# A change to a kernel

A Trainium2 kernel in raw Bass. Each change is traced through the code before it is run; then its result is given, and at the end why.

## The inputs

From the reference program:

~~~python
D_MODEL = 1024
BATCH = 1
SEQ = 256
DEPTH = 1
N_HEADS = 8
QK_NOPE_DIM = 64
QK_ROPE_DIM = 32
V_HEAD_DIM = 64
Q_LORA_RANK = 384
KV_LORA_RANK = 256
ROPE_BASE = 10000.0
Q_BLOCK = 128
QK_DIM = QK_NOPE_DIM + QK_ROPE_DIM
ATTN_WIDTH = N_HEADS * V_HEAD_DIM
CONV_CHANNELS = 512
CONV_KERNEL = 31
N_GROUPS = 4
EXPERTS_PER_GROUP = 8
TOP_K_IN_GROUP = 2
D_EXPERT = 128
EPS = 1e-6
SPLIT_POINTS = tuple(int(v) for v in np.cumsum([Q_LORA_RANK, KV_LORA_RANK, QK_ROPE_DIM, 2 * CONV_CHANNELS]))
IN_COLS = Q_LORA_RANK + KV_LORA_RANK + QK_ROPE_DIM + 2 * CONV_CHANNELS + 2 * D_MODEL
DEPTH_2 = 2
CHUNK = 64
N_MIXERS = 2
GDN_QK_HEADS = 8
GDN_V_HEADS = 16
GDN_HEAD_DIM = 128
GDN_QK_WIDTH = GDN_QK_HEADS * GDN_HEAD_DIM
GDN_V_WIDTH = GDN_V_HEADS * GDN_HEAD_DIM
GDN_CONV_CH = 2 * GDN_QK_WIDTH + GDN_V_WIDTH
GDN_IN_WIDTH = GDN_CONV_CH + GDN_V_WIDTH + 2 * GDN_V_HEADS
CONV_WIDTH = 4
FOX_HEADS = 16
FOX_HEAD_DIM = 64
FOX_WIDTH = FOX_HEADS * FOX_HEAD_DIM
def setup_inputs(seed=0):
    out = dict(first_inputs(seed))
    for name, value in second_inputs(seed + 1).items():
        if name != "x":
            out[name + "_2"] = value
    return out
def setup_inputs(seed=0):
    import zlib
    import numpy as np
    out = dict(_drawn_inputs(seed))
    spreads = {}
    factors = {'ada_b': 3.096,
     'norm1_g': 8.0,
     'norm2_g': 5.966,
     'q_norm_g': 8.0,
     'kv_norm_g': 8.0,
     'conv_b': 8.0,
     'conv_ln_g': 8.0,
     'conv_ln_b': 8.0,
     'router_group_b': 8.0,
     'router_expert_b': 8.0,
     'final_norm_g': 2.706,
     'ada_b_2': 3.192,
     'a_norm_w_2': 3.118,
     'b_qn_w_2': 8.0,
     'b_kn_w_2': 8.0,
     'b_f_bias_2': 27.64}
    for name, (base, spread) in spreads.items():
        noise = np.random.default_rng([zlib.crc32(name.encode()), seed]).standard_normal(out[name].shape)
        drawn = base * np.exp(spread * noise) if base else spread * noise
        out[name] = __import__('jax').numpy.asarray(drawn.astype(out[name].dtype))
    for name, factor in factors.items():
        out[name] = (out[name] * factor).astype(out[name].dtype)
    return out
~~~

## The kernel

This version passes the check below. Parts that the changes do not touch are left out, as marked.

~~~python
from contextlib import ExitStack
import numpy as np
import concourse.bass as bass
from concourse import mybir
F32 = mybir.dt.float32
F32R = mybir.dt.float32r
I32 = mybir.dt.int32
ALU = mybir.AluOpType
ACT = mybir.ActivationFunctionType
AXX = mybir.AxisListType.X
T = 256
# ... lines 12 to 21 stand in the diff
BLOCKS = ("eye", "big", "m0", "m1", "m2", "m3", "m4", "m5", "m0T")
CIDX = {n: i * 128 for i, n in enumerate(CONSTS)}
# ... lines 24 to 43 left out
def chunks():
    out = []
    def add(name, src, rows, *cols):
        out.append((name, src, rows, cols))
    def ada(a, b):
# ... lines 49 to 55 left out
    def halves(name, src, c0, c1, rows=D, n=256):
        for x, c in (("a", c0), ("b", c1)):
            add(name + x, src, (0, rows), (c, c + n))
# ... lines 59 to 73 left out
    for n, src, rows, c in (("wo", "w_o_attn", 512, 0), ("wco", "w_conv_out", 512, 0), ("wout0", "w_out", D, 0), ("wout1", "w_out", D, 512)):
# ... lines 75 to 77 left out
        if n == "wout1":
            ada(7, 9)
        add(n + "a", src, (0, rows), (c, c + w))
        add(n + "b", src, (0, rows), (c + w, c + 2 * w))
    ada(9, 10)
# ... lines 83 to 90 stand in the diff
                add(f"ada{j}" + "ab"[x], "ada_w", part[0], (512 * j, 512 * j + 512))
            else:
                add(f"ada2_{j // 6 - 2}_{j % 6}" + "ab"[x], f"ada_w_2.{j // 6 - 2}", *part)
# ... lines 94 to 116 left out
    return out
def sizes():
# ... lines 119 to 125 stand in the diff
        at += 128 * n
    return out, at
class Sig:
# ... lines 129 to 132 left out
    def up(self, key):
        self.done += 1
        assert self.place[key] == self.done, (key, self.done)
        return self.sem
    def at(self, key):
# ... lines 138 to 141 left out
    def wait_ge(self, sig, key):
        v = sig.at(key)
        if self.past.get(sig.sem.name, 0) < v:
            self.past[sig.sem.name] = v
            self.e.wait_ge(sig.sem, v)
# ... lines 147 to 153 left out
    for _ in gen:
# ... lines 155 to 160 left out
    for _ in main:
# ... lines 162 to 180 left out
                break
ORDER = [c[0] for c in chunks()]
# ... lines 183 to 195 stand in the diff
    return out
# ... lines 197 to 213 stand in the diff
for _name, _k in (("g_mx", 1), ("g_d", 4), ("g_e", 4), ("g_s", 1), ("g_v", 1), ("g_oh", 4), ("g_ix", 4), ("g_mi", 1), ("pr", 32),
                  ("es", 8), ("e_mx", 1), ("e_d", 8), ("e_e", 8), ("e_s", 1), ("e_r", 1), ("pp", 8), ("v1", 1), ("o1", 8),
# ... lines 216 to 230 left out
G4, H2, K8 = range(4), range(2), range(8)
def build_program(nc, ins, out):
    ctx = ExitStack()
    with ctx:
        def sb(name, shape, dt=F32):
            return ctx.enter_context(nc.sbuf_tensor(name, shape, dt))
        def sig(name, events, by=1):
            return Sig(ctx.enter_context(nc.semaphore(name)), list(events), by)
# ... lines 239 to 249 left out
        tmpb = sb("tmpb", [128, 512])
# ... lines 251 to 257 stand in the diff
        xH2 = sb("xH2", [128, 8, T], F32R)
        xL2 = sb("xL2", [128, 8, T], F32R)
        wH2 = sb("wH2", [128, 2, 2048], F32R)
        wL2 = sb("wL2", [128, 2, 2048], F32R)
        with ExitStack() as part:
            def sb1(name, shape, dt=F32):
                return part.enter_context(nc.sbuf_tensor(name, shape, dt))
            A = sb1("arena", [128, 17408])
            St = sb1("St", [128, 4, 4, 128])
            vnw = sb1("vnw", [128, 2, 4, 128])
            Ein = sb1("Ein", [128, 4, 2, 128])
# ... lines 269 to 285 stand in the diff
            return cst[0:p, CIDX[name]:CIDX[name] + n]
# ... lines 287 to 290 left out
        def halves(a):
            return a.rearrange("p (q n) -> p q n", q=2)
        def fours(a):
            return a.rearrange("p (i n) -> p i n", i=4)
        def raw(name, kt=1):
            return ring[:, SPOT[name][0]:SPOT[name][1]].rearrange("p (k n) -> p k n", k=kt)
# ... lines 297 to 305 left out
        gat = A[:, 10872:14968].rearrange("p (k t) -> p k t", k=16)
        oT1 = A[:, 14968:15992].rearrange("p (k t) -> p k t", k=4)
        m1k = A[:, 0:512].rearrange("p (k t) -> p k t", k=2)
        yc = A[:, 3584:5632].rearrange("p (k t) -> p k t", k=8)
# ... lines 310 to 327 left out
        rowi = small[:, 600:608].bitcast(I32)
# ... lines 329 to 355 left out
        fx, fm, cum = s3(0), s3(1), s3(2)
        ncT = small[0:16, 320:576]
# ... lines 358 to 373 left out
        def loaded(name):
            if name[:2] == "ov":
                return l_over[int(name[2:]) % 4]
            return l_slot[ORDER.index(name) % NLOAD]
# ... lines 378 to 383 left out
        ada_acc = sig("ada_acc", [(j, k) for j in range(2, 24) for k in K8])
# ... lines 385 to 388 left out
        mod_d = sig("mod_d", [(u, i) for u in G4 for i in range((4, 2, 3, 2)[u])])
# ... lines 390 to 396 stand in the diff
        def lo_of(name, q):
            return lo_d if by_dve(name, q) else lo_p
# ... lines 399 to 414 left out
        at_qk, at_t, at_pv = sig("at_qk", K8), sig("at_t", K8), sig("at_pv", K8)
        at_max = sig("at_max", [(h, n) for h in K8 for n in range(3)])
        at_nrm = sig("at_nrm", [(h, n) for h in K8 for n in range(3)])
# ... lines 418 to 444 stand in the diff
        pj_t = sig("pj_t", [(*t, i) for t in TILES if t[1] != "z" for i in range(3)])
# ... lines 446 to 473 left out
        cs_a = sig("cs_a", [(g, q, n) for g in G4 for q in H2 for n in range(3)])
        PG = [("ao", g) for g in G4] + [("bo", g) for g in H2]
# ... lines 476 to 482 stand in the diff
        fp_h = sig("fp_h", [(g, n) for g in G4 for n in ("q", "z")])
# ... lines 484 to 490 left out
        def routed(name):
            at, k = ROUTE[name]
            a = small[:, at:at + 2 * k]
# ... lines 494 to 504 stand in the diff
                return lat_p, x
# ... lines 506 to 514 left out
        def freed_by(name):
            if name[:3] == "ada":
                j = int(name[3:-1]) if name[3] != "2" or name[4] != "_" else 12 + 6 * int(name[5]) + int(name[7])
# ... lines 518 to 530 stand in the diff
                while self.n < 4 * SPLIT.index(name) + 4:
                    self.go()
# ... lines 533 to 539 stand in the diff
                split.need(base + "a")
                for _ in range(4):
# ... lines 542 to 555 left out
        def tensor_program(e):
            pe = e.e
            freed = {b: () for b in range(8)}
            def bank(b):
                for s, key in freed[b]:
                    e.wait_ge(s, key)
                return banks[b]
            def until(b, *events):
                freed[b] = events
            def mm(o, l, r, start=True, stop=True):
                return pe.matmul(o, l, r, start=start, stop=stop, skip_group_check=True)
# ... lines 567 to 577 left out
            def parts(name, kt):
                i = SPLIT.index(name) % 2
                return (wH2[:, i, :].rearrange("p (k n) -> p k n", k=kt), wL2[:, i, :].rearrange("p (k n) -> p k n", k=kt))
            cols = []
# ... lines 582 to 609 left out
            def ada(j):
# ... lines 611 to 627 left out
            def linear3(base, u, done, keys, use, free, first=False):
                if first:
                    wh, wl = parts(base + "a", 8)
# ... lines 631 to 643 left out
                for j in range(2 if first else 0, 4):
                    name = base + "ab"[j // 2]
                    wh, wl = parts(name, 8)
# ... lines 647 to 657 left out
            def conv_in(x, n, ks):
                name = f"cv{x}" + "ab"[n]
                wh, wl = parts(name, 4)
# ... lines 661 to 793 left out
            def tiles4(base, at, src, ready):
                for x in range(2):
                    w = raw(base + "ab"[x], 4)
                    e.wait_ge(loaded(base + "ab"[x]), base + "ab"[x])
                    for j in range(4):
# ... lines 799 to 801 left out
                        for k in range(4):
                            for s, key in ready:
                                e.wait_ge(s, key)
                            i = mm(p[:, 256 * (j % 2):256 * (j % 2) + 256], w[:, k, 128 * j:128 * j + 128], src[:, k, :], k == 0, k == 3)
                        i.then_inc(wo_p.up(at + t))
# ... lines 807 to 809 left out
            def w_out():
                for t in range(8):
                    name = f"wout{t // 4}" + "ab"[t // 2 % 2]
                    w = raw(name, 8)
                    e.wait_ge(loaded(name), name)
# ... lines 815 to 823 stand in the diff
                        stat(1, t - 4, 6)
# ... lines 825 to 828 left out
            def route():
                w = raw("rt", 8)
                e.wait_ge(loaded("rt"), "rt")
# ... lines 832 to 854 left out
                mm(p[:, 8:12], C("ones"), oh[:, 1, :], False, True).then_inc(rt_p.up("rank"))
# ... lines 856 to 861 left out
            def gather():
                for k in range(8):
                    p = bank(3 + k % 4)
                    e.wait_ge(pick_d, (3, 1))
                    e.wait_ge(hk_d, (k // 4, 1))
# ... lines 867 to 878 stand in the diff
                e.wait_ge(pick_d, (4, 1))
# ... lines 880 to 882 left out
                i.then_inc(pick_p.up("w"))
                until(7, (rt_d, "ws"))
            def turn_pick(i):
# ... lines 886 to 890 left out
                m.then_inc(pick_p.up(i))
                until(7, (pick_a, i))
# ... lines 893 to 904 stand in the diff
                p = bank(2)
                e.wait_ge(hid_d, u)
# ... lines 907 to 918 stand in the diff
            def scatter(t, i):
# ... lines 920 to 922 left out
                e.wait_ge(pick_a, t // 2)
# ... lines 924 to 929 left out
            def decays():
                w = raw("ba", 8)
                e.wait_ge(loaded("ba"), "ba")
# ... lines 933 to 1148 left out
            def out_proj(name, g, u, last=False):
# ... lines 1150 to 1152 left out
                for n in range(8):
                    wn = f"{name}{g}" + "ab"[n // 4]
                    wh, wl = parts(wn, 4)
# ... lines 1156 to 1170 left out
            def forgets():
                w = raw("ff", 8)
                e.wait_ge(loaded("ff"), "ff")
                p = bank(3)
                for q in range(2):
# ... lines 1176 to 1198 stand in the diff
                wh, wl = parts(name, 8)
                for q in range(2):
                    p = bank(q)
                    r = slice(128 * q, 128 * q + 128)
                    for k in range(8):
                        e.wait_ge(lo_of(name, k // 2), (name, k // 2))
# ... lines 1205 to 1211 left out
                wh, wl = parts(name, 8)
# ... lines 1213 to 1223 left out
            def fox_project(g):
# ... lines 1225 to 1228 left out
                for i in range(2):
# ... lines 1230 to 1233 left out
                    if i == 0:
                        mm(p[:, :], C("blk1"), fsq[g % 2][:, 0:512]).then_inc(fp_p.up((g, "s0")))
                    else:
                        mm(p[:, :], C("blk1"), fsq[g % 2][:, 512:1024]).then_inc(fp_p.up((g, "s1")))
# ... lines 1238 to 1240 left out
            def fox_head(h):
                g, i, n = h // 4, h % 4, h % 2
                X = fqk[g % 2]
# ... lines 1244 to 1250 stand in the diff
                e.wait_ge(fp_h, (g, "q"))
# ... lines 1252 to 1306 left out
            weave(tiles4("wo", 0, oT1, [(at_o, 7)]), (gln, 1), (gad, 0.5))
            each(gln)
            weave(tiles4("wco", 8, cacc, [(cn_a, ("s", 3))]), (gad, 1))
# ... lines 1310 to 1316 left out
            for u in range(42):
# ... lines 1318 to 1325 left out
                if 1 <= u < 41:
# ... lines 1327 to 1333 stand in the diff
            warm(1, 5)
# ... lines 1335 to 1369 left out
        def scalar_program(e):
            act = e.e
            def fn(o, a, func, scale=1.0, bias=0.0):
                return act.activation(o, a, func, scale=scale, bias=bias)
            def cp(o, a, scale=1.0):
                return act.activation(o, a, ACT.Copy, scale=scale)
            def high():
# ... lines 1377 to 1385 stand in the diff
                        cp(wH2[:, n % 2, c], raw(name)[:, 0, c]).then_inc(hi_a.up((name, q)))
# ... lines 1387 to 1398 left out
            def root(u, b):
                e.wait_ge(stat_p, (u, 7))
                fn(rstd[:, 0, :], banks[b][:, 0:256], ACT.Ln, 1.0 / D, epsc).then_inc(root_a.up((u, 0)))
# ... lines 1402 to 1512 left out
            def high_tokens():
                for h in range(2):
                    for q in range(2):
                        e.wait_ge(hk_p, h)
                        cp(hkH[:, q, 512 * h:512 * h + 512], banks[3 + 2 * h + q][:, :]).then_inc(hk_a.up((h, q)))
            def gather():
                e.wait_ge(rt_d, "gd")
                fn(routed("g_e"), routed("g_d"), ACT.Exp).then_inc(xg_a.up("g"))
# ... lines 1521 to 1532 stand in the diff
                cp(flat(pickT[:, 2 * i:2 * i + n, :]), banks[7][:, 0:256 * n]).then_inc(pick_a.up(i))
            def silu_up(u):
                e.wait_ge(up_p, u)
                if u >= 2:
                    e.wait_ge(hid_d, u - 2)
                fn(silu[:, u % 2, :], banks[u % 2][:, 0:128], ACT.Silu).then_inc(sil_a.up(u))
            def turn_hid(u):
                e.wait_ge(tr_p, u)
                if u >= 2:
                    e.wait_ge(dn_p, u - 2)
                cp(hidT[:, u % 2, :], banks[2][:, 0:128]).then_inc(ht_a.up(u))
            def high_y(t):
                e.wait_ge(dn_p, 8 * t + 7)
# ... lines 1546 to 1754 left out
            def high_fox(g):
                for q in range(2):
                    e.wait_ge(fh_o, 8 * g + 4 * q + 3)
                    e.wait_ge(op_p, ("bo", g - 1, 7) if g else ("ao", 3, 7))
# ... lines 1759 to 1772 stand in the diff
                split.need(name)
# ... lines 1774 to 1869 left out
            fn(gat[:, :, :], gat[:, :, :], ACT.Sigmoid).then_inc(gate_a.up(0))
# ... lines 1871 to 1875 left out
            for k in range(8):
# ... lines 1877 to 1886 stand in the diff
                    gather_over(u - 8)
# ... lines 1888 to 1897 left out
            fn(rstd[:, 1, :], rstd[:, 1, :], ACT.Ln, 1.0 / D, epsc).then_inc(root_a.up((2, 2)))
            e.wait_ge(root_a, (2, 2))
            fn(rstd[:, 1, :], rstd[:, 1, :], ACT.Exp, -0.5).then_inc(root_a.up((2, 3)))
# ... lines 1901 to 1936 left out
        def vector_program(e):
# ... lines 1938 to 1940 left out
            def stt(o, a, s, b, op0, op1):
                return dve.scalar_tensor_tensor(o, a, s, b, op0, op1)
            def ts(o, a, s1, op0, s2=None, op1=None):
                return dve.tensor_scalar(o, a, s1, s2, op0) if op1 is None else dve.tensor_scalar(o, a, s1, s2, op0, op1)
            def cp(o, a):
                return dve.tensor_copy(o, a)
            def red(o, a, op):
                return dve.tensor_reduce(o, a, AXX, op)
            def minus(o, x, h):
                return tt(o, x, h.bitcast(F32), ALU.subtract)
# ... lines 1951 to 1965 left out
            def ada(j):
# ... lines 1967 to 2156 left out
            def gated(at):
                for t in range(8):
                    yield
                    if t % 2:
                        e.wait_ge(gate_a, 0)
                        e.wait_ge(wo_p, at + t)
                        p = banks[(t // 2) % 4]
                        for j in (t - 1, t):
                            g = gat[:, at + j, :]
                            tt(g, p[:, 256 * (j % 2):256 * (j % 2) + 256], g, ALU.mult).then_inc(wo_d.up(at + j))
            def add_x(u, n, p, gate, at=None):
                at = 256 * (n % 2) if at is None else at
                stt(xT[:, n, :], p[:, at:at + 256], adaT[:, gate + n:gate + n + 1], xT[:, n, :],
                    ALU.mult, ALU.add).then_inc(x_d.up((u, n)))
            def w_out():
# ... lines 2172 to 2178 stand in the diff
            def low_tokens(h):
                for q in range(2):
                    e.wait_ge(hk_a, (h, q))
                    c = slice(512 * h, 512 * h + 512)
                    minus(hkL[:, q, c], banks[3 + 2 * h + q][:, :], hkH[:, q, c]).then_inc(hk_d.up((h, q)))
            def route():
# ... lines 2185 to 2273 left out
                after("rows")
# ... lines 2275 to 2280 stand in the diff
            def gated_up(u):
# ... lines 2282 to 2285 left out
                stt(hid[:, u % 2, :], silu[:, u % 2, :], wsl[:, u:u + 1], banks[u % 2][:, 128:256], ALU.mult, ALU.mult).then_inc(hid_d.up(u))
            def low_y(t):
                for j in range(2):
# ... lines 2289 to 2291 left out
                    minus(ysL[:, 512 * j:512 * j + 512], banks[3 + 2 * (t % 2) + j][:, :], ysH[:, 512 * j:512 * j + 512]).then_inc(y_d.up((t, j)))
# ... lines 2293 to 2506 left out
            def out_proj(name, g, u, gate, last=False):
                for n in range(8):
# ... lines 2509 to 2516 left out
                    else:
                        e.wait_ge(*((oa_d, (name, g - 1, n)) if g else (x_d, ("s" if u == 3 else u - 1, n))))
                        stt(xT[:, n, :], banks[n % 2][:, 0:256], adaT[:, gate + n:gate + n + 1], xT[:, n, :],
                            ALU.mult, ALU.add).then_inc(oa_d.up((name, g, n)))
# ... lines 2521 to 2537 stand in the diff
                name = f"fvz{g}a"
                split.need(name)
# ... lines 2540 to 2651 left out
            e.wait_ge(norm_h, (0, 7))
            e.wait_ge(at_o, 7)
            for k in range(8):
                stt(hT[:, k, :], xT[:, k, :], modA[:, k:k + 1], rstd[:, 0, :], ALU.mult, ALU.mult).then_inc(norm_d.up((1, k, "y")))
# ... lines 2656 to 2669 stand in the diff
                if 2 <= u and (u - 2) % 8 == 7:
# ... lines 2671 to 2728 left out
        def gpsimd_program(e):
            pool = e.e
            def minus(o, x, h):
                return pool.tensor_tensor(o, x, h.bitcast(F32), ALU.subtract)
# ... lines 2733 to 2741 left out
            def normed(u, shift):
                for k in range(8):
                    e.wait_ge(norm_d, (u, 7 if u else k, "l"))
                    pool.tensor_scalar(hT[:, k, :], hT[:, k, :], shift(k), None, ALU.add).then_inc(norm_h.up((u, k)))
# ... lines 2746 to 2754 left out
            def load_over(j):
                name = f"ov{j}"
# ... lines 2757 to 2762 stand in the diff
            last = [None]
            def finish():
                t, last[0] = last[0], None
                if t:
# ... lines 2767 to 2770 left out
                    if n == "z":
                        if g >= 2:
                            e.wait_ge(cs_d, (g - 2, "o1"))
                        elif g == 1:
                            e.wait_ge(ada_col, 23)
                        else:
                            e.wait_ge(dec_p, 0)
# ... lines 2778 to 2808 left out
            def back(g):
                def faded(c):
                    at = 32 * (c % 2) + 16 * (c // 2) + 4 * g
# ... lines 2812 to 2877 left out
            for x in range(2):
                if x:
                    split.need("cv1b")
                for k in range(4 * x, 4 * x + 4):
                    e.wait_ge(norm_d, (0, k, "l"))
                    pool.tensor_scalar(hT[:, k, :], hT[:, k, :], adaT[:, k:k + 1], None, ALU.add).then_inc(norm_h.up((0, k)))
# ... lines 2884 to 2890 left out
            each(gx_)
# ... lines 2892 to 2901 stand in the diff
            e.wait_ge(dn_p, 39)
# ... lines 2903 to 2931 left out
        def sync_program(e):
            sp = e.e
            def load(n):
                name = ORDER[n]
# ... lines 2936 to 2941 stand in the diff
                if SPOT[name][1] > FIRST and name not in EARLY:
# ... lines 2943 to 2950 stand in the diff
            sp.dma_start(vec[:, :], ins["vec"]).then_inc(l_vec.up(0), 16)
# ... lines 2952 to 2954 left out
            sp.dma_start(cst[:, 0:256], ins["cst"][:, 0:256]).then_inc(l_cst.up(0), 16)
            sp.dma_start(xT[:, :, :], ins["xT"]).then_inc(l_x.up(0), 16)
            for n in range(3, len(ORDER)):
                load(n)
                if ORDER[n] == "gt0b":
                    sp.dma_start(cst[:, 256:NCONST], ins["cst"][:, 256:NCONST]).then_inc(l_cst2.up(0), 16)
# ... lines 2961 to 2966 left out
        def _(e):
            sync_program(Lane(e))
        @block.tensor
        def _(e):
            tensor_program(Lane(e))
        @block.scalar
        def _(e):
            scalar_program(Lane(e))
        @block.vector
        def _(e):
            vector_program(Lane(e))
        @block.gpsimd
        def _(e):
# ... lines 2980 to 3015 left out
def layout(inputs):
    a = {k: np.asarray(v) for k, v in inputs.items()}
    def cols(x):
# ... lines 3019 to 3048 left out
    exw = np.empty((32, 128, 3072), np.float32)
    for i in range(32):
        g, e = divmod(i, 8)
        up = np.concatenate([tiled(a["expert_w_gate"][0, g, e]), tiled(a["expert_w_up"][0, g, e])], 2)
# ... lines 3053 to 3060 left out
def kernel(**inputs):
# ... lines 3062 to 3065 left out
    ins = {n: nc.dram_tensor(f"in_{n}", x.shape, mybir.dt.from_np(x.dtype), kind="ExternalInput").ap()
# ... lines 3067 to 3072 left out
~~~

## The check

Each version is built for the chip and then run in the instruction-level simulator with its race detector on. The run must end, and the outputs must be finite and agree with the reference within bounds. A version can fail by a data race, a semaphore race, a deadlock, NaN or inf, wrong values, a read of memory that it has not written, or a refusal by the build. The simulator fills memory that was never written with NaN and refuses most reads of bytes that still belong to an earlier tile.

## Change 1, to the kernel above

~~~diff
--- before.py
+++ after.py
@@ -12,10 +12,11 @@
 D = 1024
 EPS = 1e-6
 RING = 20480
-LONG = 26624
+LONG = 28672
+OVER = 37888
 FIRST = 8192
 LATE = 6144
-NLOAD = 8
+NLOAD = 12
 BIG = 1.0e30
 NEG = -3.0e38
 CONSTS = ("ident", "ones", "blkU", "blk1", "triU", "sel0", "sel1", "fox", "perm", "iota")
@@ -83,8 +84,12 @@
     add("rt", "router", (0, D), (0, 36))
     h = 0
     for u in range(40):
-        add(f"ex{u}" if u < 32 else f"ov{u - 32}", "expert", None, (0, 3072))
-        while h < 28 and 10 * h <= 7 * u + 10:
+        if u < 32:
+            add(f"ex{u}", "expert", None, (0, 2048))
+            add(f"dn{u}", "expert", None, (2048, 3072))
+        else:
+            add(f"ov{u - 32}", "expert", None, (0, 3072))
+        while u and h < 28 and 8 * h <= 7 * u + 1:
             j, x = 10 + h // 2, h % 2
             part = (512 * x, 512 * x + 512), (512 * (j % 6), 512 * (j % 6) + 512)
             if j < 12:
@@ -119,7 +124,7 @@
     at, out = 0, {}
     for name, source, rows, cols in chunks():
         if source == "expert":
-            out[name] = (0, 3072)
+            out[name] = (0, cols[0][1] - cols[0][0])
             continue
         n = sum(b - a for a, b in cols) * ((rows[1] - rows[0]) // 128 if rows else 1)
         out[name] = (at, n)
@@ -183,13 +188,23 @@
 PLACE, _TOTAL = sizes()
 WIDE = ORDER[ORDER.index("woa"):ORDER.index("gqk0a")]
 EARLY = ("ada3a", "ada1a", "ada3b", "rt")
-SPLIT = [n for n in ORDER if PLACE[n][1] == 2048 and n[:3] != "ada" and n[0] not in "uw"]
+SPLIT = [n for n in ORDER if n[:2] == "ov" or PLACE[n][1] == 2048 and n[:3] != "ada" and n[0] not in "uw"]
+def expert_spots():
+    four = (0, 3072, RING, RING + 3072)
+    out = {f"ex{u}": four[u % 4] for u in range(32)}
+    out.update((f"dn{u}", four[u % 4] + 2048) for u in range(32))
+    out.update((f"ov{j}", (LONG, LONG + 3072, LONG + 6144, *four, LONG)[j]) for j in range(8))
+    for n in ORDER[ORDER.index("rt"):ORDER.index("ov0")]:
+        if n[:3] == "ada":
+            out[n] = 6144 if n[-1] == "a" else RING + 6144
+    return {**out, "gqk0a": 0, "gqk0b": 6144, "ba": 2048}
+EXPERTS = expert_spots()
 def ring_spots():
     out, at = {}, 0
     for name in ORDER:
         k = PLACE[name][1]
-        at = {"ada3a": RING, "wob": 0, "ada4a": FIRST, "wout0a": 6144, "wout0b": 0, "ada7a": FIRST, "wout1a": 2048, "ada9a": 16384, "rt": RING + 1024, "ex0": 0, "ada1b": 4096, "ov6": LONG - 3072, "ada2_1_5b": 10240, "ov7": RING}.get(name, at)
-        if at + k > (LONG if name in EARLY or "ex4" in out and name in WIDE else RING if name in WIDE else FIRST if "gt3b" not in out else LATE):
+        at = {"ada3a": RING, "wob": 0, "ada4a": FIRST, "wout0a": 6144, "wout0b": 0, "ada7a": FIRST, "wout1a": 2048, "ada9a": 16384, "rt": RING + 1024, "ada1b": 4096, **EXPERTS}.get(name, at)
+        if name not in EXPERTS and at + k > (LONG if name in EARLY else RING if name in WIDE else FIRST if "gt3b" not in out else LATE):
             at = 0
         out[name] = (at, at + k)
         at += k
@@ -197,17 +212,16 @@
 SPOT = ring_spots()
 def before(n):
     lo, hi = SPOT[ORDER[n]]
-    if ORDER[n][:2] == "ov":
-        out = [f"ov{int(ORDER[n][2:]) - 4}"] if int(ORDER[n][2:]) > 3 else []
-    else:
-        out = [m for m in ORDER[n % NLOAD:n:NLOAD] if m[:2] != "ov"][-1:]
+    out = []
     for m in range(n - 1, max(-1, n - 40), -1):
         a, b = SPOT[ORDER[m]]
         if a < hi and lo < b:
             out.append(ORDER[m])
     return out
 def by_dve(name, q):
-    if name[:2] in ("cv", "in") or name[0] in "ab":
+    if name[:2] == "ex":
+        return q == 3 and name != "ex0"
+    if name[:2] in ("cv", "in", "ov") or name[0] in "ab":
         return q % 2 == 1
     return q == 3 and (name[0] == "f" or name[:4] == "gqk0")
 ROUTE, _n = {}, 72
@@ -251,7 +265,7 @@
         tmpc = sb("tmpc", [128, 512])
         sqn = sb("sqn", [128, 512])
         with ExitStack() as part:
-            ring = part.enter_context(nc.sbuf_tensor("ring", [128, LONG], F32))
+            ring = part.enter_context(nc.sbuf_tensor("ring", [128, OVER], F32))
         sb("ring_start", [128, LATE])
         ogH = sb("ogH", [128, 4, T], F32R)
         ogL = sb("ogL", [128, 4, T], F32R)
@@ -269,17 +283,16 @@
             sz = sb1("sz", [128, 4, 256])
         with ExitStack() as part:
             sb1("ring_end", [128, LONG - RING])
-            xg = sb1("xg", [128, 8, 640])
+            xg = sb1("xg", [128, 8, 512])
             hkH = sb1("hkH", [128, 2, D], F32R)
             hkL = sb1("hkL", [128, 2, D], F32R)
             pick = sb1("pick", [128, 2, 640], F32R)
             pickT = sb1("pickT", [128, 5, T], F32R)
             ysH = sb1("ysH", [128, D], F32R)
             ysL = sb1("ysL", [128, D], F32R)
-            silu = sb1("silu", [128, 2, 128])
-            hid = sb1("hid", [128, 2, 128])
-            hidT = sb1("hidT", [128, 2, 128])
             wsl = sb1("wsl", [128, 40])
+        silu, hid = ((tmpb[:, 256 * i:256 * i + 256]).rearrange("p (n t) -> p n t", n=2) for i in range(2))
+        hidT = tmpc[:, 0:256].rearrange("p (n t) -> p n t", n=2)
         accs = [sz[:, 2 * i:2 * i + 2, :].rearrange("p i n -> p (i n)") for i in range(2)]
         banks = [ctx.enter_context(nc.psum_tensor(f"bank{i}", [128, 512], F32)) for i in range(8)]
         def C(name, p=128, n=128):
@@ -390,7 +403,7 @@
         r2_d = sig("r2_d", ["g", 0, 1, 2])
         norm_d = sig("norm_d", [(u, k, n) for u in G4 for k, n in ([(k, "y") for k in K8] if u == 1 else AHEAD if u else sum(HALVES, []))] + [(4, k, "y") for k in K8])
         norm_a = sig("norm_a", [(u, k) for u in G4 for k in K8])
-        norm_h = sig("norm_h", [(u, k) for u in (0, 2, 3) for k in K8])
+        norm_h = sig("norm_h", [(u, k) for u in range(4) for k in K8])
         hi_a = sig("hi_a", [(n, q) for n in SPLIT for q in G4])
         lo_d = sig("lo_d", [(n, q) for n in SPLIT for q in G4 if by_dve(n, q)])
         lo_p = sig("lo_p", [(n, q) for n in SPLIT for q in G4 if not by_dve(n, q)])
@@ -418,27 +431,26 @@
         at_exp = sig("at_exp", [(h, n) for h in K8 for n in H2])
         at_pt, at_o = sig("at_pt", K8), sig("at_o", K8)
         gate_a = sig("gate_a", [0])
-        wo_p, wo_d = sig("wo_p", range(16)), sig("wo_d", range(16))
-        yc_h = sig("yc_h", K8)
+        wo_p, wo_d = sig("wo_p", range(24)), sig("wo_d", range(16))
         cn_p = sig("cn_p", range(2))
         cn_d = sig("cn_d", [("c", n) for n in G4] + [("n", n) for n in G4])
         cn_a = sig("cn_a", [("q", n) for n in G4] + ["ln", "e"] + [("s", n) for n in G4])
-        wu_p = sig("wu_p", K8)
         x_d = sig("x_d", [(u, k) for u in (1, 2, "s", 3, 4) for k in K8])
         oa_d = sig("oa_d", [(n, g, k) for n, g in (("ao", 0), ("ao", 1), ("ao", 2), ("bo", 0)) for k in K8])
         U40 = range(40)
         hk_p = sig("hk_p", H2)
-        hk_a, hk_d = (sig(n, [(h, q) for h in H2 for q in H2]) for n in ("hk_a", "hk_d"))
+        hk_a = sig("hk_a", [(h, q) for h in H2 for q in H2])
+        hk_d = sig("hk_d", [(h, q) for h in H2 for q in H2] + [("g", t, h) for t in range(5) for h in H2])
         rt_p, rt_d = sig("rt_p", ["lg", "rank"]), sig("rt_d", STEPS)
         pick_d = sig("pick_d", [(t, q) for t in range(5) for q in H2])
         pick_p, pick_a = sig("pick_p", ["w", 0, 1, 2, "o0", "o1"]), sig("pick_a", [0, 1, 2, "o0", "o1"])
-        xg_p, xg_a = sig("xg_p", K8), sig("xg_a", ["g", 0, 1, 2, 3, 4, 5, "e", 6, 7])
+        xg_p, xg_a = sig("xg_p", K8), sig("xg_a", ["g", 0, 1, 2, 3, (0, 0), 4, 5, "e", 6, 7, (0, 1)] + [(t, h) for t in range(1, 5) for h in H2])
         up_p, sil_a, hid_d, tr_p, ht_a, dn_p = (sig(n, U40) for n in ("up_p", "sil_a", "hid_d", "tr_p", "ht_a", "dn_p"))
         y_a, y_d = (sig(n, [(t, j) for t in range(5) for j in H2]) for n in ("y_a", "y_d"))
         sc_p = sig("sc_p", [(t, i) for t in range(5) for i in G4])
         xt_d = sig("xt_d", [(t, n) for t in G4 for n in K8])
-        dec_p = sig("dec_p", range(3))
-        dec_d, dec_a = sig("dec_d", range(10)), sig("dec_a", range(7))
+        dec_p = sig("dec_p", range(6))
+        dec_d, dec_a = sig("dec_d", range(14)), sig("dec_a", range(10))
         pj_p = sig("pj_p", TILES)
         pj_a = sig("pj_a", TILES)
         pj_s = sig("pj_s", [(*t, i) for t in TILES for i in range(3)])
@@ -476,7 +488,6 @@
         op_a = sig("op_a", [(*p, q) for p in PG for q in H2])
         op_h = sig("op_h", [(*p, q) for p in PG for q in H2])
         op_p = sig("op_p", [(*p, n) for p in PG for n in K8])
-        fg_p, fg_d, fg_a = sig("fg_p", range(3)), sig("fg_d", range(4)), sig("fg_a", range(3))
         fp_p = sig("fp_p", [(g, n) for g in G4 for n in (0, 1, 2, 3, "v0", "v1", "s0", "s1", "z")])
         fp_a = sig("fp_a", [(g, n) for g in G4 for n in (1, 3, "q0", "l0", "e0", "q1", "l1", "e1", "z", "z1", "z2", "z3")])
         fp_d = sig("fp_d", [(g, n) for g in G4 for n in (0, 2, "v0", "v1", "n0", "n1")])
@@ -494,11 +505,10 @@
             return a if k == 1 else halves(a)
         def ada_name(j):
             return f"ada{j}" if j < 12 else f"ada2_{j // 6 - 2}_{j % 6}"
-        def under_split():
-            names = [n for n in WIDE if SPOT[n][0] < RING and 12288 < SPOT[n][1]]
-            return [freed_by([n for n in names if (n[:3] == "ada") == x][-1])[0] for x in (False, True)]
         def used(name):
             x = 2 * (name[-1] == "b") + 1
+            if name[:2] in ("ex", "ov"):
+                return up_p, int(name[2:]) + 32 * (name[0] == "o")
             if name[:2] == "cv":
                 return cv_p, (int(name[2]), x // 2)
             if name[:2] == "in":
@@ -518,13 +528,15 @@
                 if j < 2:
                     return [(ada_pe, (j, name[-1]))]
                 return [(ada_acc, (j, 7 if name[-1] == "b" else 3))]
+            if name[:2] == "ov":
+                return [(dn_p, 32 + int(name[2:]))]
+            if name[:2] == "dn":
+                return [(dn_p, int(name[2:]))]
             if name in SPLIT:
                 return [(lo_of(name, q), (name, q)) for q in range(4)]
-            if name[:2] in ("ex", "ov"):
-                return [(dn_p, int(name[2:]) + 32 * (name[0] == "o"))]
             x = 4 * (name[-1] == "b") + 3
             return [{"in1": (lat_p, 4), "uq": (qkv_p, ("q", 3)), "ukv": (qkv_p, ("v", 1)), "rt": (rt_p, "lg"), "ba": (dec_p, 0),
-                     "ff": (fg_p, 0), "wo": (wo_p, x), "wco": (wo_p, 8 + x), "wout0": (wu_p, x // 2), "wout1": (wu_p, 4 + x // 2)}
+                     "ff": (dec_p, 3), "wo": (wo_p, x), "wco": (wo_p, 8 + x), "wout0": (wo_p, 16 + x // 2), "wout1": (wo_p, 20 + x // 2)}
                     [name[:-1] if name[0] == "w" else name]]
         class Split(Steps):
             def need(self, name):
@@ -533,7 +545,7 @@
             def ahead(self, name, n):
                 i = SPLIT.index(name) + 1
                 for _ in range(n):
-                    if i < len(SPLIT) and self.n < 4 * i + 4 and SPLIT[i][:4] != "gqk0":
+                    if i < len(SPLIT) and self.n < 4 * i + 4 and SPLIT[i][:2] not in ("ex", "ov") and SPLIT[i][:4] != "gqk0":
                         self.go()
         def beside(split, base, sink, first=False):
             if first:
@@ -815,9 +827,9 @@
                     b = (t // 2) % 4
                     p = bank(b) if t % 2 == 0 else banks[b]
                     for k in range(8):
-                        e.wait_ge(yc_h, k)
+                        e.wait_ge(norm_h, (1, k))
                         i = mm(p[:, 256 * (t % 2):256 * (t % 2) + 256], w[:, k, 128 * (t % 2):128 * (t % 2) + 128], yc[:, k, :], k == 0, k == 7)
-                    i.then_inc(wu_p.up(t))
+                    i.then_inc(wo_p.up(16 + t))
                     if t % 2:
                         until(b, (x_d, (1, t)))
                     elif t >= 4:
@@ -867,12 +879,12 @@
                     gathered(p[:, :], k, 0, 512).then_inc(xg_p.up(k))
                     until(3 + k % 4, (xg_a, k))
             def gather_over(i):
-                p = bank(7)
+                p = bank(2)
                 e.wait_ge(pick_d, (4, 1))
                 for k in range(4):
                     m = gathered(p[:, 128 * k:128 * k + 128], 4 * i + k, 512, 640)
                 m.then_inc(pick_p.up(f"o{i}"))
-                until(7, (pick_a, f"o{i}"))
+                until(2, (pick_a, f"o{i}"))
             def weigh():
                 p = bank(7)
                 e.wait_ge(rt_d, "wf")
@@ -893,12 +905,16 @@
             def expert(u):
                 return f"ex{u}" if u < 32 else f"ov{u - 32}"
             def up(u):
-                t, w = u // 8, raw(expert(u))
-                p = bank(u % 2)
-                e.wait_ge(loaded(expert(u)), expert(u))
+                t, name = u // 8, expert(u)
+                wh, wl = parts(name, 8)
+                p = bank(u % 2)[:, 0:256]
+                c = slice(128 * (t % 2), 128 * (t % 2) + 128)
                 for k in range(8):
-                    e.wait_ge(*((xg_a, k) if t < 4 else (pick_a, "o1")))
-                    i = mm(p[:, 0:256], xg[:, k, 128 * t:128 * t + 128], w[:, 0, 256 * k:256 * k + 256], k == 0, k == 7)
+                    e.wait_ge(lo_of(name, k // 2), (name, k // 2))
+                    e.wait_ge(hk_d, ("g", t, k // 4))
+                    mm(p, xH2[:, k, c], wh[:, k, :], k == 0, False)
+                    mm(p, xH2[:, k, c], wl[:, k, :], False, False)
+                    i = mm(p, xL2[:, k, c], wh[:, k, :], False, k == 7)
                 i.then_inc(up_p.up(u))
                 until(u % 2, (hid_d, u))
             def turn_hid(u):
@@ -907,12 +923,14 @@
                 tr(p[:, 0:128], hid[:, u % 2, :]).then_inc(tr_p.up(u))
                 until(2, (ht_a, u))
             def down(u):
-                t, w = u // 8, raw(expert(u))
+                t, name = u // 8, f"dn{u}" if u < 32 else f"ov{u - 32}"
+                w = raw(name)[:, 0, -1024:]
+                e.wait_ge(loaded(name), name)
                 e.wait_ge(ht_a, u)
                 for j in range(2):
                     b = 3 + 2 * (t % 2) + j
                     p = bank(b) if u % 8 == 0 else banks[b]
-                    i = mm(p[:, :], hidT[:, u % 2, :], w[:, 0, 2048 + 512 * j:2560 + 512 * j], u % 8 == 0, u % 8 == 7)
+                    i = mm(p[:, :], hidT[:, u % 2, :], w[:, 512 * j:512 * j + 512], u % 8 == 0, u % 8 == 7)
                     if u % 8 == 7:
                         until(b, (y_d, (t, j)))
                 i.then_inc(dn_p.up(u))
@@ -1176,23 +1194,23 @@
                     for k in range(8):
                         e.wait_ge(norm_h, (3, k))
                         i = mm(p[:, 16 * q:16 * q + 16], hT[:, k, 128 * q:128 * q + 128], w[:, k, :], k == 0, k == 7)
-                i.then_inc(fg_p.up(0))
-                until(3, (fg_d, 0))
+                i.then_inc(dec_p.up(3))
+                until(3, (dec_d, 10))
                 yield
                 yield
                 p = bank(4)
-                e.wait_ge(fg_d, 2)
+                e.wait_ge(dec_d, 12)
                 mm(p[:, 0:16], C("triU"), fx[:, 0, :])
                 mm(p[:, 16:32], C("triU"), fx[:, 1, :], True, False)
-                mm(p[:, 16:32], C("ones"), fx[:, 0, :], False, True).then_inc(fg_p.up(1))
-                until(4, (fg_d, 3))
+                mm(p[:, 16:32], C("ones"), fx[:, 0, :], False, True).then_inc(dec_p.up(4))
+                until(4, (dec_d, 13))
                 yield
                 p = bank(5)
-                e.wait_ge(fg_d, 3)
+                e.wait_ge(dec_d, 13)
                 for q in range(2):
                     i = tr(p[0:16, 128 * q:128 * q + 128], cum[:, q, :])
-                i.then_inc(fg_p.up(2))
-                until(5, (fg_a, 2))
+                i.then_inc(dec_p.up(5))
+                until(5, (dec_a, 9))
                 yield
             def fox_vz(g):
                 name = f"fvz{g}a"
@@ -1244,7 +1262,7 @@
                 r0 = 64 * (i % 2)
                 qt, kt = X[r0:r0 + 64, i // 2, :], X[r0:r0 + 64, 2 + i // 2, :]
                 p = bank(3)
-                e.wait_ge(fg_a, 2)
+                e.wait_ge(dec_a, 9)
                 mm(p[:, 0:256], C("ident", 16, 128)[:, h:h + 1].broadcast_to([16, 128]), ncT).then_inc(fh_p[0].up(h))
                 until(3, (fh_c, (h, 2)))
                 p = bank(4)
@@ -1327,7 +1345,7 @@
                     turn_hid(u - 1)
                 if 2 <= u:
                     down(u - 2)
-                for _ in range((u + 1) * 7 // 5 - u * 7 // 5):
+                for _ in range((u + 1) * 7 // 4 - u * 7 // 4):
                     next(gad, None)
                 if 11 <= u and (u - 11) % 8 < 4:
                     scatter((u - 11) // 8, (u - 11) % 8)
@@ -1377,9 +1395,8 @@
                 for n, name in enumerate(SPLIT):
                     for q in range(4):
                         e.wait_ge(loaded(name), name)
-                        if name[:4] == "gqk0":
-                            for s, key in under_split():
-                                e.wait_ge(s, key)
+                        if name == "ex0":
+                            e.wait_ge(ada_acc, (9, 7))
                         if n >= 2:
                             e.wait_ge(*used(SPLIT[n - 2]))
                         c = slice(512 * q, 512 * q + 512)
@@ -1521,12 +1538,24 @@
                 for k in range(8):
                     e.wait_ge(xg_p, k)
                     cp(xg[:, k, 0:512], banks[3 + k % 4][:, :]).then_inc(xg_a.up(k))
+                    if k == 3:
+                        group(0, 0)
                     if k == 5:
                         e.wait_ge(rt_d, "ed")
                         fn(routed("e_e"), routed("e_d"), ACT.Exp).then_inc(xg_a.up("e"))
             def gather_over(i):
                 e.wait_ge(pick_p, f"o{i}")
-                cp(xg[:, 4 * i:4 * i + 4, 512:640], fours(banks[7][:, :])).then_inc(pick_a.up(f"o{i}"))
+                e.wait_ge(hk_d, ("g", 0, 1))
+                cp(xg[:, 4 * i:4 * i + 4, 0:128], fours(banks[2][:, :])).then_inc(pick_a.up(f"o{i}"))
+            def group(t, h):
+                if t >= 2:
+                    e.wait_ge(up_p, 8 * t - 9)
+                if t == 4:
+                    e.wait_ge(pick_a, "o1")
+                else:
+                    e.wait_ge(xg_a, 4 * h + 3)
+                s, c = slice(4 * h, 4 * h + 4), 128 * (t % 4)
+                cp(xH2[:, s, 128 * (t % 2):128 * (t % 2) + 128], xg[:, s, c:c + 128]).then_inc(xg_a.up((t, h)))
             def turn_pick(i):
                 e.wait_ge(pick_p, i)
                 n = 2 if i < 2 else 1
@@ -1759,14 +1788,14 @@
                     cp(ogH[:, 2 * q:2 * q + 2, :], fo[:, 4 * g + 2 * q:4 * g + 2 * q + 2, :]).then_inc(op_a.up(("bo", g, q)))
             def forgets():
                 yield
-                e.wait_ge(fg_d, 1)
-                fn(fm, fm, ACT.Exp).then_inc(fg_a.up(0))
-                e.wait_ge(fg_a, 0)
-                fn(fm, fm, ACT.Ln, 1.0, 1.0).then_inc(fg_a.up(1))
-                yield
-                yield
-                e.wait_ge(fg_p, 2)
-                fn(ncT, banks[5][0:16, 0:256], ACT.Copy, -1.0).then_inc(fg_a.up(2))
+                e.wait_ge(dec_d, 11)
+                fn(fm, fm, ACT.Exp).then_inc(dec_a.up(7))
+                e.wait_ge(dec_a, 7)
+                fn(fm, fm, ACT.Ln, 1.0, 1.0).then_inc(dec_a.up(8))
+                yield
+                yield
+                e.wait_ge(dec_p, 5)
+                fn(ncT, banks[5][0:16, 0:256], ACT.Copy, -1.0).then_inc(dec_a.up(9))
                 yield
             def fox_vz(g):
                 name = f"fvz{g}a"
@@ -1877,10 +1906,17 @@
                 e.wait_ge(norm_d, (1, k, "y"))
                 fn(hT[:, k, :], hT[:, k, :], ACT.Identity, bias=adaT[:, 24 + k:25 + k]).then_inc(norm_a.up((1, k)))
             high_tokens()
+            split.need("ex0")
             gather()
+            group(0, 1)
+            split.need("ex1")
             for u in range(42):
                 if u < 40:
                     silu_up(u)
+                if u < 38:
+                    split.need(f"ex{u + 2}" if u < 30 else f"ov{u - 30}")
+                if u % 8 in (2, 3) and u < 32:
+                    group(u // 8 + 1, u % 8 - 2)
                 if 2 <= u < 5:
                     turn_pick(u - 2)
                 if 8 <= u < 10:
@@ -2172,7 +2208,7 @@
                 for t in range(8):
                     yield
                     if t % 2:
-                        e.wait_ge(wu_p, t)
+                        e.wait_ge(wo_p, 16 + t)
                         e.wait_ge(ada_out, 5)
                         add_x(1, t - 1, banks[(t // 2) % 4], 16)
                         add_x(1, t, banks[(t // 2) % 4], 16)
@@ -2275,6 +2311,11 @@
                 ts(v["row"][:, 0, :], rows, v["og"][:, 1:2], ALU.add).then_inc(rt_d.up("row"))
                 after("row")
                 cp(rowi, v["row"][:, 0, :]).then_inc(rt_d.up("rowi"))
+            def group(t, h):
+                e.wait_ge(xg_a, (t, h))
+                s, c = slice(4 * h, 4 * h + 4), 128 * (t % 4)
+                w = slice(128 * (t % 2), 128 * (t % 2) + 128)
+                minus(xL2[:, s, w], xg[:, s, c:c + 128], xH2[:, s, w]).then_inc(hk_d.up(("g", t, h)))
             def weigh():
                 e.wait_ge(pick_p, "w")
                 cp(wsl[:, :], banks[7][:, 0:40]).then_inc(rt_d.up("ws"))
@@ -2521,17 +2562,17 @@
                     yield
             def forgets():
                 yield
-                e.wait_ge(fg_p, 0)
+                e.wait_ge(dec_p, 3)
                 e.wait_ge(op_p, ("ao", 3, 7))
                 tt(fx, halves(banks[3][:, 0:32]), row[:, RIDX["b_f_bias_2"]:RIDX["b_f_bias_2"] + 16].rearrange("p (o n) -> p o n", o=1)
-                   .broadcast_to([128, 2, 16]), ALU.add).then_inc(fg_d.up(0))
-                e.wait_ge(fg_d, 0)
-                stt(fm, fx, -1.0, fx, ALU.mult, ALU.min).then_inc(fg_d.up(1))
-                e.wait_ge(fg_a, 1)
-                stt(fx, fx, 0.0, fm, ALU.min, ALU.subtract).then_inc(fg_d.up(2))
-                yield
-                e.wait_ge(fg_p, 1)
-                cp(cum, halves(banks[4][:, 0:32])).then_inc(fg_d.up(3))
+                   .broadcast_to([128, 2, 16]), ALU.add).then_inc(dec_d.up(10))
+                e.wait_ge(dec_d, 10)
+                stt(fm, fx, -1.0, fx, ALU.mult, ALU.min).then_inc(dec_d.up(11))
+                e.wait_ge(dec_a, 8)
+                stt(fx, fx, 0.0, fm, ALU.min, ALU.subtract).then_inc(dec_d.up(12))
+                yield
+                e.wait_ge(dec_p, 4)
+                cp(cum, halves(banks[4][:, 0:32])).then_inc(dec_d.up(13))
                 yield
                 yield
             def fox_vz(g):
@@ -2656,14 +2697,21 @@
             low_tokens(0)
             route()
             gad = chain(*[ada(j) for j in range(10, 24)])
+            group(0, 0)
+            group(0, 1)
+            split.need("ex1")
             for u in range(42):
                 if u == 1:
                     weigh()
                     gated_up(0)
                 if 1 <= u < 40:
                     gated_up(u)
-                for _ in range((u + 1) * 7 // 5 - u * 7 // 5):
+                for _ in range((u + 1) * 7 // 4 - u * 7 // 4):
                     next(gad, None)
+                if u < 38:
+                    split.need(f"ex{u + 2}" if u < 30 else f"ov{u - 30}")
+                if u % 8 in (2, 3) and u < 32:
+                    group(u // 8 + 1, u % 8 - 2)
                 if u == 30:
                     tt(gain2[:, :], vcol("final_norm_g", 0, 8), vcol("final_norm_g", 0, 8), ALU.mult).then_inc(r2_d.up("g"))
                     modulation(2, 56, 15, vcol("norm_w_2", 0, 8), vcol("final_norm_g", 0, 8))
@@ -2757,6 +2805,12 @@
                 for m in before(ORDER.index(name)):
                     for s, key in freed_by(m):
                         e.wait_ge(s, key)
+                if j > 3:
+                    e.wait_ge(loaded(f"ov{j - 4}"), f"ov{j - 4}")
+                if j < 3:
+                    e.wait_ge(xg_a, (4, 1))
+                    e.wait_ge(hk_d, ("g", 4, 1))
+                    e.wait_ge(pick_p, "o1")
                 pool.indirect_dma_start(raw(name)[:, 0, :], None, ins["exw"], bass.IndirectOffsetOnAxis(ap=rowi[:, j:j + 1], axis=0),
                                         bounds_check=4095, oob_is_err=False
                                         ).then_inc(loaded(name).up(name), 16)
@@ -2892,10 +2946,15 @@
             for j in range(8):
                 e.wait_ge(wo_d, 8 + j)
                 e.wait_ge(cn_d, ("n", 3))
-                pool.tensor_tensor(yc[:, j, :], gat[:, j, :], gat[:, 8 + j, :], ALU.add).then_inc(yc_h.up(j))
-            e.wait_ge(rt_d, "rowi")
-            for j in range(8):
-                load_over(j)
+                pool.tensor_tensor(yc[:, j, :], gat[:, j, :], gat[:, 8 + j, :], ALU.add).then_inc(norm_h.up((1, j)))
+            for u in range(40):
+                split.need(f"ex{u}" if u < 32 else f"ov{u - 32}")
+                e.wait_ge(rt_d, "rowi")
+                if u == 28:
+                    for j in range(3):
+                        load_over(j)
+                if 31 <= u < 36:
+                    load_over(u - 28)
             split.need("gqk0b")
             normed(2, lambda k: adaT[:, 48 + k:49 + k])
             each(project(0))
@@ -2936,6 +2995,8 @@
                 if name[:2] == "ov":
                     return
                 off, k = PLACE[name]
+                for m in [m for m in ORDER[n % NLOAD:n:NLOAD] if m[:2] != "ov"][-1:]:
+                    e.wait_ge(loaded(m), m)
                 for m in before(n):
                     for s, key in freed_by(m):
                         e.wait_ge(s, key)
@@ -2943,8 +3004,9 @@
                     e.wait_ge(gt_p, 15)
                 if SPOT[name][1] > RING and name not in EARLY:
                     e.wait_ge(stat_p, (1, 7))
-                if name[:2] == "ex":
-                    source = ins["exw"][128 * int(name[2:]):128 * int(name[2:]) + 128, :]
+                if name[:2] in ("ex", "dn"):
+                    u, c = int(name[2:]), slice(0, 2048) if name[0] == "e" else slice(2048, 3072)
+                    source = ins["exw"][128 * u:128 * u + 128, c]
                 else:
                     source = ins["wts"][off:off + 128 * k].rearrange("(p n) -> p n", n=k)
                 sp.dma_start(ring[:, SPOT[name][0]:SPOT[name][1]], source).then_inc(loaded(name).up(name), 16)
~~~

### Trace

1. Hunks in order.
- Constants: LONG 28672, OVER 37888, NLOAD 12.
- `chunks`: an expert becomes `ex` (2048) plus `dn` (1024); the ada pacing changes.
- `sizes`, SPLIT, `expert_spots`, `ring_spots`, `before`, `by_dve`: new ring placement and split lists.
- Allocation: ring widened, `xg` cut to 512, `silu`/`hid` put in `tmpb`, `hidT` in `tmpc`.
- Semaphores: `yc_h`→`norm_h`, `wu_p`→`wo_p`, `fg_*`→`dec_*`; `hk_d` and `xg_a` extended.
- `used`/`freed_by`/`ahead`: new entries.
- PE: `up` does three F32R products, `down` reads `dn`, `gather_over` moves to bank 2.
- Scalar, vector, pool: expert splits and `group`; overflow loads at u=28 and 31..35.
- SP: waits the previous load on its slot.

2. Addresses, in floats from the ring start. `ring_start` 6144, `ogH` to 7168, `ogL` to 8192, `xH2` to 10240, `xL2` to 12288, `wH2` to 16384, `wL2` to 20480 = RING. The arena runs 20480..37888 = OVER. St ends at 39936, vnw at 40960, Ein at 41984, `sz` at 43008. Second part: `xg` 28672..32768, `hkH` to 34816, `hkL` to 36864, `pick` to 38144, `pickT` to 39424, `ysH` to 40448, `ysL` to 41472, `wsl` to 41512. Does it reach `sz`, which holds `accs`? 41512 < 41984, so no. The peak stays at 43008, so space is unchanged.

3. Expert spots. `ex`/`dn` fill 0..6144 and 20480..26624; ada halves take 6144..8192 and 26624..28672, ending at LONG. None meets `xH2`..`wL2`. Earlier adas did lie in 8192..20480 (`ada9a` at 16384). Can `ex0` splits overwrite them? High waits `ada_acc, (9, 7)` and the low parts wait on the high part. `group(0, 0)` follows `split.need("ex0")` on scalar, so `xH2` is covered too. `yc` (24064..26112) is guarded by SP's wait on `stat_p (1,7)`.

4. `up`. `parts(name, 8)` gives [128,8,256]; `xH2[:, k, c]` is 128 wide and the output is 256 columns of bank u%2. Slot parity comes from SPLIT order ex0..ex31, ov0..ov7. High of ex{u+2} waits `used(SPLIT[n-2])` = `up_p u`, emitted after `silu_up(u)`. Trips: u=0 gives ex2, u=29 gives ex31, u=30 gives ov0, u=37 gives ov7. Every (name, q) has one low owner through `by_dve`. The writes of `wL2` follow the high copy, which follows `up_p u`.

5. `group`. `xg_a` order is g,0..3,(0,0),4,5,e,6,7,(0,1), which is what `gather` then `group(0,1)` emits; the later ones come at u=2,3,10,11,18,19,26,27. Slot t%2 is reused after `up_p 8t-9`: for t=2 that is 7, for t=4 it is 23, the last `up` of tile t-2. Vector waits `xg_a (t,h)`, so `xL2` inherits the order. PE waits `hk_d ("g",t,k//4)`; for up(8) that was emitted at u=3. `hk_d` needs `low_tokens(1)` before `group`; that call is in left-out lines and its old order still stands.

6. `gather_over` writes `xg` columns 0:128. The readers of tile 0 are scalar's copies and vector's subtraction; `hk_d ("g",0,1)` follows both. Tile 4 reads c = 128*(4%4) = 0 after `pick_a o1`. Bank 2: could PE's turn_hid(7) wait `pick_a o0` while scalar waits on PE? Scalar at u=8 needs only up_p 8 and the ex10 load before `gather_over(0)`. PE's call site lies in the left-out lines 1318–1325; a call under loop 8 ahead of `turn_hid`, matching scalar's, makes no cycle.

7. SP progress. ex10 stands behind dn9, which waits dn_p 5 (PE loop 7), and behind ada half h=8, which needs half 6 consumed. Two `next` calls per half would give 14 calls at u=7: 8*7//4 = 14. Vector calls `next` before its `need`, so it gets there. At vector u=10, call 19 wants half 9, loaded after dn11, which waits dn_p 7, PE loop 9: no cycle. The last half, 27, is loaded after dn31 (216 ≤ 218). The body of `ada` is left out; the old 58 calls for 14 adas fit four each.

8. Overflow loads. Pool at u=28 issues ov0..ov2 over 28672..37888, covering `xg`, `hkH`, `hkL` and 1024 columns of `pick`. Are the readers done? `xg_a (4,1)` and `hk_d ("g",4,1)` close `xg`; `pick_p o1` closes PE's reads of hkH, hkL and pick, since matmuls complete in program order and the turns and `w` precede o1 in the list. Later scatters use `pickT` at 38144 and up. Those waits need scalar and vector u=27, so up_p 27, and pool has already made ex27 and ex28: no cycle.

9. ov3 at u=31 waits dn_p 28 and ex28's lows; PE loop 30 needs ex30 only. ov4 waits dn_p 29, ov5 dn_p 30, ov6 dn_p 31 at u=34 (PE loop 33 needs ov1, split at pool u=33). ov7 overlaps ov0 and waits dn_p 32 at u=35: PE loop 34 needs ov2, done at pool u=34. Each of ov4..ov7 also waits for the load four before it, so no semaphore has two DMAs in flight. `gqk0a` and `ba` over ov3 wait dn_p 35.

10. Load semaphores. SP waits `loaded(m)` for the prior load on the slot before it issues. The Trainium skill, DMA page, warns about two DMAs in flight sharing one semaphore; this wait prevents that. Data reuse is covered by `before` and `freed_by`: `ex` by its lows, `dn` and `ov` by dn_p.

11. Merged semaphores. `norm_h (1,j)` is raised by pool between (0,·) and normed(2). `wo_p` 16..23 is raised by PE after wco. `wout1b` gives x=7, so 20+3 = 23. `dec_p` 3..5, `dec_d` 10..13 and `dec_a` 7..9 match their uses, each raised by the engine that raised the `fg_` one. Five semaphores go and four slots come.

12. Moved scratch. `silu` and `hid` fill tmpb 0..512, `hidT` tmpc 0..256; shapes [128,2,128] are right and the old two-slot waits remain. Whether other code touches tmpb or tmpc in the expert phase is in left-out lines. `ysL` now reaches Ein; norm 2 reads the scattered x, so projection comes after the last scatter. `raw(name)[:, 0, -1024:]` means columns 2048..3072 for `ov` and all of `dn`.

13. Weighing. No printed line gives a fault. The riskiest new access is the indirect load of ov0..ov2 over xg, hkH, hkL and pick, closed by `e.wait_ge(pick_p, "o1")` with the two waits above it. The remaining doubt is the unseen use of tmpb/tmpc and the unseen yield count of `ada`. The forecast is a pass.

Verdict before the run: it passes the check (chance of passing: 75 in 100).

### Result

The version passed the check. It also gave the right result on a Trainium2 chip.

## Why change 1 passed

A near version deadlocked:

~~~text
DeadlockException: Deadlock detected!
simulate(): machine quiescent with 40 timeline(s) still parked — deadlock:
  core 0 I-12144: parked on SemWait { wait: SyncWait { sync_type: semaphore, id: 190, ant_name: Some("sil_a"), wait_mode: sem_ge_imm, wait_value: Some(34), wait_reg: None }, receive_overhead_ns: 11 }
  core 0 I-13844: parked on SemWait { wait: SyncWait { sync_type: semaphore, id: 194, ant_name: Some("dn_p"), wait_mode: sem_ge_imm, wait_value: Some(33), wait_reg: None }, receive_overhead_ns: 8 }
[cut]
~~~

From that version to this one:

~~~diff
--- before.py
+++ after.py
@@ -213,8 +213,5 @@
 def before(n):
     lo, hi = SPOT[ORDER[n]]
-    if ORDER[n][:2] == "ov":
-        out = [f"ov{int(ORDER[n][2:]) - 4}"] if int(ORDER[n][2:]) > 3 else []
-    else:
-        out = [m for m in ORDER[n % NLOAD:n:NLOAD] if m[:2] != "ov"][-1:]
+    out = []
     for m in range(n - 1, max(-1, n - 40), -1):
         a, b = SPOT[ORDER[m]]
@@ -2809,4 +2806,6 @@
                     for s, key in freed_by(m):
                         e.wait_ge(s, key)
+                if j > 3:
+                    e.wait_ge(loaded(f"ov{j - 4}"), f"ov{j - 4}")
                 if j < 3:
                     e.wait_ge(xg_a, (4, 1))
@@ -2997,4 +2996,6 @@
                     return
                 off, k = PLACE[name]
+                for m in [m for m in ORDER[n % NLOAD:n:NLOAD] if m[:2] != "ov"][-1:]:
+                    e.wait_ge(loaded(m), m)
                 for m in before(n):
                     for s, key in freed_by(m):
~~~

The tightest place is the Pool loop, where one queue both makes half of the low parts of each `ov` (q 0 and 2, by `by_dve`) and issues the later indirect loads. `load_over(4)` runs at u=32, before `split.need("ov1")` at u=33. Here it waits for `ov0` only to have landed (`e.wait_ge(loaded(f"ov{j - 4}"), ...)`). Its ring bytes, 3072..6144, were those of ex29/dn29, so the space wait is dn_p event 29.

The near version put `ov{j-4}` into `before`, and the loader waited on `freed_by(m)`. For ov4 that is dn_p event 32, value 33, which is the parked wait in the message. down(32) comes in PE loop 34, after up(33) and up(34), whose low parts q 0 and 2 Pool makes at u=33 and u=34. So up(33) never runs, and the `sil_a` wait for value 34 (event 33) also stays parked. That I-13844 is Pool is likely; the message does not name engines.

The rule comes from the code: reusing a load semaphore whose loads are each awaited at their own count needs the earlier load complete, not its data consumed. The DMA page supports the part kept, warning against two DMAs in flight on one semaphore. Overlapping bytes keep their consumption wait. ov7 does wait dn_p event 32 over ov0, but at u=35, after ov2 is split.

The trace in hindsight. The forecast was right. Step 9 decided it: ov4 waits dn_p 29, ov7 alone waits dn_p 32, and Pool has made ov2 by then. It also noted the wait for the load four before and gave its purpose, and step 10 did the same for SP's loads; step 9 did not say that a consumption wait for `ov0` before `load_over(4)` would deadlock. Recounted, the addresses, event values and loop trips hold. Steps 5, 6, 7 and 12 rested in part on left-out lines: the call of `low_tokens(1)`, PE's call of `gather_over`, the body of `ada`, and other uses of tmpb and tmpc. The simulator pass settles these for its check, and the chip run gave the right result.

To carry over. When a queue both issues a prefetch and prepares operands that consumers need, check whether each wait before the prefetch asks for the earlier load's landing or its consumption, and whether that consumption needs later work on the same queue.
